# A change to a kernel

A Trainium2 kernel in Tile. Each change is traced through the code before it is run; then its result is given, and at the end why.

## The inputs

From the reference program:

~~~python
D_MODEL = 1024
BATCH = 1
SEQ = 256
DEPTH = 2
N_MIXERS = 2
N_A_LAYERS = (DEPTH + 1) // 2
N_B_LAYERS = DEPTH // 2
N_VRES = max(N_B_LAYERS - 1, 0)
D_FF = 2816
CHUNK = 128
D_SGU = 2 * D_MODEL
SGU_GROUPS = 16
SGU_GROUP_DIM = D_SGU // SGU_GROUPS
RWKV_HEAD = 64
RWKV_HEADS = D_MODEL // RWKV_HEAD
DECAY_LORA = 64
AAA_LORA = 64
MV_LORA = 32
GATE_LORA = 160
GN_EPS = 64e-5
LN_EPS = 1e-5
DN_ALPHA = (2 * DEPTH) ** 0.25
DN_BETA = (8 * DEPTH) ** -0.25
kernel_name = "hybrid_sgu_rwkv7_macaron_deepnorm"
_first_inputs = setup_inputs
_narrow_inputs = setup_inputs
~~~

The reference program's inputs, by name, type and shape:

~~~text
x: float32 [1, 256, 1024]
ln_g: float32 [2, 3, 1024]
ln_b: float32 [2, 3, 1024]
ffn_w_in: float32 [2, 2, 1024, 5632]
ffn_w_out: float32 [2, 2, 2816, 1024]
sgu_w_in: float32 [1, 1024, 4096]
sgu_b_in: float32 [1, 4096]
sgu_ln_g: float32 [1, 2048]
sgu_ln_b: float32 [1, 2048]
sgu_w_sp: float32 [1, 16, 128, 128]
sgu_b_sp: float32 [1, 16, 128]
sgu_w_out: float32 [1, 2048, 1024]
rwkv_mu: float32 [1, 6, 1024]
rwkv_w_rkv: float32 [1, 3, 1024, 1024]
rwkv_w0: float32 [1, 1024]
rwkv_w1: float32 [1, 1024, 64]
rwkv_w2: float32 [1, 64, 1024]
rwkv_a0: float32 [1, 1024]
rwkv_a1: float32 [1, 1024, 64]
rwkv_a2: float32 [1, 64, 1024]
rwkv_v0: float32 [0, 1024]
rwkv_v1: float32 [0, 1024, 32]
rwkv_v2: float32 [0, 32, 1024]
rwkv_g1: float32 [1, 1024, 160]
rwkv_g2: float32 [1, 160, 1024]
rwkv_k_k: float32 [1, 1024]
rwkv_k_a: float32 [1, 1024]
rwkv_r_k: float32 [1, 16, 64]
rwkv_gn_g: float32 [1, 1024]
rwkv_gn_b: float32 [1, 1024]
rwkv_w_o: float32 [1, 1024, 1024]
~~~

## The kernel

This version passes the check below. Parts that the changes do not touch are left out, as marked.

~~~python
import contextlib
import math
import numpy as np
import concourse.bacc as bacc
import concourse.bass as bass
import concourse.tile as tile
from concourse import mybir
from concourse.bass_utils import run_bass_kernel_spmd
F32 = mybir.dt.float32
F32R = mybir.dt.float32r
AF = mybir.ActivationFunctionType
ALU = mybir.AluOpType
AX = mybir.AxisListType
PSUM = bass.MemoryType.PSUM
DRAM = bass.MemoryType.DRAM
PE = mybir.EngineType.PE
SP = mybir.EngineType.SP
ENG = {PE, SP}
P = 128
D = 1024
DFF = 2816
NB = DFF // 256
DSGU = 2048
ALPHA = 4 ** 0.25
LN_EPS = 1e-5
GN_EPS = 64e-5
KAPPA = math.exp(-0.5)
NH = 16
LOAD_AHEAD = 8
SPLIT_AHEAD = 5
NOSYNC = mybir.DependencyInfo(mybir.DependencyClass.NoSync, mybir.DependencyReason.DATA)
ONCE = {"mu", "muT", "bsp", "bspT", "wc"}
N_RAW, N_W, N_WX, N_S4 = 4, 4, 6, 22
AHEAD = 4
def consts():
    i = np.arange(P)
    same = (i[:, None] // 64) == (i[None, :] // 64)
    tri = (same & (i[:, None] <= i[None, :])).astype(np.float32)
    s, t = (i % 64)[:, None], np.arange(64)[None, :]
    mask = np.concatenate([(s < t), (s <= t)], 1).astype(np.float32)
    return {
        "c_ident": np.eye(P, dtype=np.float32),
        "c_tri": tri, "c_mask": mask,
        "c_one": np.ones((1, D), np.float32),
        "c_eye32": np.eye(32, dtype=np.float32).reshape(1, 1024),
    }
class Stream:
    def __init__(self, tc, raw, wh, wl):
        self.tc, self.nc, self.raw, self.wh, self.wl = tc, tc.nc, raw, wh, wl
        self.units, self.loaded, self.done = [], [], []
        self.last, self.shut, self.native = {}, [], set()
        self.ext, self.turn, self.top = None, 0, -1
        self.ring = [None] * (N_W + N_WX)
    def add(self, parts):
        self.units.append(parts)
        return len(self.units) - 1
# ... lines 57 to 65 left out
    def load(self, now, upto=None):
        while len(self.loaded) < (upto or len(self.units)):
# ... lines 68 to 71 left out
            t = self.raw.tile([P, 1024], F32, tag="raw", name=f"raw{v}")
# ... lines 73 to 75 left out
    def advance(self, now, ahead, upto=None):
# ... lines 77 to 80 left out
        while len(self.done) < min(n, self.top + 1 + ahead, len(self.loaded)):
# ... lines 82 to 92 left out
            h = hp.tile([P, 1024], F32R, tag=f"wh{t}", name=f"wh{u}", bufs=1)
            l = lp.tile([P, 1024], F32R, tag=f"wl{t}", name=f"wl{u}", bufs=1)
# ... lines 95 to 100 left out
    def get(self, i):
        return self.done[i]
class Builder:
# ... lines 104 to 116 left out
    def extra(self, kind):
        if self.ext:
            self.ext.close()
        self.ext = contextlib.ExitStack()
        pool = self.ext.enter_context(self.tc.tile_pool(name="ext" + kind, bufs=1, reuse_waits="tile"))
        self.ws.ext = pool if kind == "w" else None
        self.xpool = pool if kind == "s" else None
    def op(self, fn, *keys):
        self.ops.append((fn, keys, self.ahead))
    def flush(self):
        if self.late:
            self.op(self.late)
        self.late = None
    def after(self, inst, other):
        self.tc.add_manual_dep(inst.ins, other.ins.name, NOSYNC, reason="slot")
    def w(self, key):
        return self.ws.get(self.uid[key])
    def run(self, first):
        for i, (_, keys, _) in enumerate(self.ops):
            for k in keys:
                if k not in self.uid:
                    self.uid[k] = self.ws.add(self.defs[k])
                    if k[0] in self.native:
                        self.ws.native.add(self.uid[k])
                self.ws.last[self.uid[k]] = i
        self.ws.load(-1, 2)
        first()
        for i, (fn, keys, ahead) in enumerate(self.ops):
            self.ws.advance(i - 1, ahead, max((self.uid[k] for k in keys), default=None))
            fn()
    def s4(self, name, dt=F32, x=False):
        self.n += 1
        if x:
            return self.xpool.tile([P, 1024], dt, tag="s4x", name=f"{name}_{self.n}", bufs=2 * N_WX)
        return self.sp.tile([P, 1024], dt, tag="s4", name=f"{name}_{self.n}")
    def small(self, name, shape, dt=F32, bufs=2):
        return self.sm.tile(shape, dt, tag=name, name=name, bufs=1 if name in ONCE or name[-1] in "01" else bufs)
    def bank(self, pool, tag, name):
        return pool.tile([P, 512], F32, tag=tag, name=name)
    def mmb(self):
        return self.bank(self.mmp, "mm", "mm")
    def tpb(self):
        return self.bank(self.tp, "tp", "tp")
    def accb(self):
        return self.bank(self.accp, "acc", "acc")
    def mm3(self, out, lh, ll, rh, rl, start, stop):
        mm = self.nc.tensor.matmul
        i = mm(out, lhsT=lh, rhs=rh, start=start, stop=False)
        mm(out, lhsT=lh, rhs=rl, start=False, stop=False)
        mm(out, lhsT=ll, rhs=rh, start=False, stop=stop)
        return i
    def split(self, h, l, src):
        self.nc.scalar.copy(h, src)
        self.nc.vector.tensor_tensor(l, src, h.bitcast(F32), op=ALU.subtract)
    def transpose8(self, src, evac, qs=(0, 1)):
        for q in qs:
            ps = self.tpb()
            for j in range(4):
                k = q * 4 + j
                self.nc.tensor.transpose(ps[:, j * P:(j + 1) * P], src[:, k * P:(k + 1) * P], self.ident)
            evac(q, ps)
    def to_cm(self, src):
        h, l = self.s4("xh", F32R), self.s4("xl", F32R)
        def evac(q, ps):
            s = slice(q * 512, q * 512 + 512)
            self.split(h[:, s], l[:, s], ps)
        self.transpose8(src, evac)
        return h, l
    def bcast(self, src, name):
        t = self.s4(name)
        self.nc.sync.dma_start(t, src.partition_broadcast(P))
        return t
    def load_gb(self, i, j):
        return self.bcast(self.a["ln_g"][i, j], "lng"), self.bcast(self.a["ln_b"][i, j], "lnb")
    def rsqrt(self, v, w):
        rs = self.small("rs", [P, w])
        self.nc.gpsimd.tensor_tensor(rs, v, self.mhalf[:, :w], op=ALU.pow)
        return rs
    def moments(self, st, eps):
        nc = self.nc
        mv = self.small("mv", [P, 2])
        nc.vector.bn_aggr(mv, st)
        ve = self.small("ve", [P, 1])
        nc.vector.tensor_scalar(ve, mv[:, 1:2], eps, None, op0=ALU.add)
        return mv, self.rsqrt(ve, 1)
    def affine(self, y, mv, rs, g, b, out):
        nc = self.nc
        nc.vector.scalar_tensor_tensor(y, y, mv[:, 0:1], g, op0=ALU.subtract, op1=ALU.mult)
        nc.vector.scalar_tensor_tensor(out, y, rs, b, op0=ALU.mult, op1=ALU.add)
    def layer_norm(self, acc, x, c, gb, store=None):
        nc = self.nc
        y = self.s4("y")
        st = self.small("st", [P, 2, 6])
        for n in range(2):
            s = slice(n * 512, n * 512 + 512)
            nc.vector.scalar_tensor_tensor(y[:, s], acc[n], c, x[:, s], op0=ALU.mult, op1=ALU.add)
            nc.vector.bn_stats(st[:, n, :], y[:, s])
        mv, rs = self.moments(st, LN_EPS / (ALPHA * ALPHA))
        xn = self.s4("x")
        for n in range(2):
            s = slice(n * 512, n * 512 + 512)
            self.affine(y[:, s], mv, rs, gb[0][:, s], gb[1][:, s], xn[:, s])
            if store is not None:
                nc.sync.dma_start(store[:, s], xn[:, s])
# ... lines 221 to 233 left out
    def def_cols(self, key, src, cols):
        v = src.rearrange("(k p) f -> p k f", p=P)
        w = 512 // len(cols)
        for u in range(4):
            parts = []
            for i, c in enumerate(cols):
                parts.append((
                    lambda t, i=i, w=w: t.rearrange("p (k g f) -> p k g f", k=2, f=w)[:, :, i, :],
                    v[:, 2 * u:2 * u + 2, c:c + w]))
            self.defs[key, u] = parts
    def keys(self, key):
        return [(key, u) for u in range(4)]
    def def_rows(self, key, src):
        self.defs[key] = [(lambda t: t, src)]
    def proj_both(self, key, xs, done, between=None):
        st = {}
        def go(m, us):
            def f():
                if m not in st:
                    st[m] = self.mmb()
                self.proj(st[m], m, xs()[m], key, us)
                if us[-1] == 3:
                    done(m, st[m])
            return f
# ... lines 258 to 262 left out
        st = {}
        def go(us):
            def f():
                if not st:
                    st[0] = self.mmb()
                self.proj(st[0], m, xs()[m], key, us)
                if us[-1] == 3:
                    done(m, st[0])
            return f
# ... lines 272 to 275 left out
    def ffn(self, i, j, S, hooks=(), store=None):
# ... lines 277 to 284 left out
        st = {"xs": [None, None], "h": {}, "hT": {}, "n": [0, 0]}
        def cm(m):
            def f():
                st["xs"][m] = self.to_cm(S["x"][m])
            return f
        def start():
            st["acc"] = [[self.accb() for n in range(2)] for m in range(2)]
        def done(c):
            def f(m, ps):
                if c not in st["h"]:
                    st["h"][c] = self.s4("h")
                hb = st["h"][c]
                o = m * 512
                nc.scalar.activation(hb[:, o + 256:o + 512], ps[:, 0:256], AF.Silu)
                nc.vector.tensor_tensor(hb[:, o:o + 256], hb[:, o + 256:o + 512], ps[:, 256:512], op=ALU.mult)
            return f
        def T(c):
            def f():
                ps = self.tpb()
                for m in range(2):
                    for k in range(2):
                        o = (k * 2 + m) * P
                        hh = m * 512 + k * P
                        nc.tensor.transpose(ps[:, o:o + P], st["h"][c][:, hh:hh + P], self.ident)
                t = self.s4("hT", F32R)
                self.split(t[:, 0:512], t[:, 512:1024], ps)
                st["hT"][c] = t
            return f
        def O(c, m, ns=(0, 1)):
            def f():
                t = st["hT"][c]
                us = [self.w((tag, "o", c, k)) for k in range(2)]
                for n in ns:
                    s = slice(n * 512, n * 512 + 512)
                    for k in range(2):
                        wh, wl = us[k]
                        o = (k * 2 + m) * P
                        self.mm3(st["acc"][m][n], t[:, o:o + P], t[:, 512 + o:512 + o + P], wh[:, s], wl[:, s],
                                 c == 0 and k == 0, c == NB - 1 and k == 1)
            self.op(f, *[(tag, "o", c, k) for k in range(2)])
        def ln(m):
            def f():
                S["x"][m] = self.layer_norm(st["acc"][m], S["x"][m], 0.5 / ALPHA, st["gb"], store and store[m])
            return f
        def gb():
            st["gb"] = self.load_gb(i, 2 * j)
        xs = lambda: st["xs"]
        if not self.late:
            self.ahead = 0
        self.op(start)
        self.op(cm(0))
        self.ahead = AHEAD
        self.flush()
        self.proj_seq((tag, "i", 0), 0, xs, done(0))
        self.proj_seq((tag, "i", 1), 0, xs, done(1), {1: [cm(1)]})
# ... lines 340 to 342 left out
        for c in range(2, NB):
            if c == 4:
                self.op(gb)
            if hooks and c in (NB - 5, NB - 3):
                self.op(hooks[c == NB - 3])
# ... lines 348 to 354 left out
        L = NB - 1
# ... lines 356 to 365 left out
    def sgu(self, S):
# ... lines 367 to 375 left out
        st = {"xs": [None, None], "p": {}, "pT": {}, "u": {}, "n": [0, 0], "bc": {}}
        def cm(m):
            def f():
                st["xs"][m] = self.to_cm(S["x"][m])
            return f
        def start():
            st["v"] = [[self.s4("vz") for h in range(2)] for m in range(2)]
            st["bv"] = [self.bcast(bin_[DSGU + h * D:DSGU + (h + 1) * D], "bv") for h in range(2)]
            st["vst"] = [self.small(f"vst{m}", [P, 4, 6]) for m in range(2)]
# ... lines 385 to 395 left out
        def start3():
            st["g"] = [self.bcast(a["sgu_ln_g"][0, h * D:(h + 1) * D], "slg") for h in range(2)]
            st["b"] = [self.bcast(a["sgu_ln_b"][0, h * D:(h + 1) * D], "slb") for h in range(2)]
        def start4():
            st["bu"] = [self.bcast(bin_[h * D:(h + 1) * D], "bu") for h in range(2)]
            st["acc"] = [[self.accb() for n in range(2)] for m in range(2)]
        def vdone(p):
            def f(m, ps):
                h, s = p // 2, slice((p % 2) * 512, (p % 2) * 512 + 512)
                v = st["v"][m][h][:, s]
                nc.vector.tensor_tensor(v, ps, st["bv"][h][:, s], op=ALU.add)
                nc.scalar.activation(v, v, AF.Gelu)
                nc.vector.bn_stats(st["vst"][m][:, p, :], v)
            return f
        def vln(m, h):
            def f():
                if h == 0:
                    st["vmom", m] = self.moments(st["vst"][m], LN_EPS)
                mv, rs = st["vmom", m]
                v = st["v"][m][h]
                self.affine(v, mv, rs, st["g"][h], st["b"][h], v)
            return f
        def wspT(h):
            def f():
                def evac(q, ps):
                    nc.scalar.copy(st["wT"][h][:, q * 512:q * 512 + 512], ps)
                self.transpose8(st["wsp"][h], evac)
            return f
        def bspT():
            ps = self.tpb()
            nc.tensor.transpose(ps[:, :16], st["bsn"], self.ident[:16, :16])
            st["bsp"] = self.small("bspT", [P, 16])
            nc.vector.tensor_copy(st["bsp"], ps[:, :16])
        def udone(p):
            def f(m, ps):
                if (p, 0) not in st["u"]:
                    t = self.s4("u")
                    for mm in range(2):
                        st["u"][p, mm] = t[:, mm * 512:mm * 512 + 512]
                u = st["u"][p, m]
                h, s = p // 2, slice((p % 2) * 512, (p % 2) * 512 + 512)
                nc.vector.tensor_tensor(u, ps, st["bu"][h][:, s], op=ALU.add)
                nc.scalar.activation(u, u, AF.Gelu)
            return f
        def M(p):
            def f():
                for m in range(2):
                    ps = self.tpb()
                    for i in range(4):
                        g = 4 * p + i
                        o = slice((g % 8) * P, (g % 8) * P + P)
                        nc.tensor.matmul(ps[:, i * P:i * P + P], lhsT=st["wT"][g // 8][:, o],
                                         rhs=st["v"][m][g // 8][:, o], start=True, stop=True)
                    for i in range(4):
                        g = 4 * p + i
                        s = slice(i * P, i * P + P)
                        u = st["u"][p, m][:, s]
                        nc.vector.scalar_tensor_tensor(u, ps[:, s], st["bsp"][:, g:g + 1], u,
                                                       op0=ALU.add, op1=ALU.mult)
            return f
        def T(p):
            def f():
                for m in range(2):
                    ps = self.tpb()
                    for i in range(4):
                        nc.tensor.transpose(ps[:, i * P:i * P + P], st["u"][p, m][:, i * P:i * P + P], self.ident)
                    t = self.s4("pT", F32R)
                    self.split(t[:, 0:512], t[:, 512:1024], ps)
                    st["pT"][p, m] = t
            return f
        def O(p, i, m):
            def f():
                t = st["pT"][p, m]
                n0 = st["n"][m]
                wh, wl = self.w(("so", 4 * p + i))
                for n in range(2):
                    s = slice(n * 512, n * 512 + 512)
                    self.mm3(st["acc"][m][n], t[:, i * P:i * P + P], t[:, 512 + i * P:512 + i * P + P],
                             wh[:, s], wl[:, s], n0 == 0, n0 == 15)
                st["n"][m] += 1
            self.op(f, ("so", 4 * p + i))
        def ln(m):
            def f():
                S["x"][m] = self.layer_norm(st["acc"][m], S["x"][m], 1.0 / ALPHA, st["gb"])
            return f
        def gb():
            st["gb"] = self.load_gb(0, 1)
        xs = lambda: st["xs"]
        self.op(start)
        self.op(cm(0))
        self.flush()
        self.proj_seq(("sv", 0), 0, xs, vdone(0))
        self.op(start2)
# ... lines 489 to 500 left out
        def group(p, m_, t_):
            for i in range(4):
                O(p, i, 0)
                O(p, i, 1)
                if i == 0:
                    self.op(m_)
                if i == 2:
                    self.op(t_)
        group(0, M(1), T(1))
        self.proj_both(("su", 3), xs, udone(3), {1: [M(2)], 3: [T(2)]})
        self.op(gb)
        self.ahead = 99
        group(1, M(3), T(3))
# ... lines 514 to 528 left out
    def rwkv(self, S):
        nc = self.nc
        a = {k[5:]: v for k, v in self.a.items() if k.startswith("rwkv_")}
        V, G, A = nc.vector, nc.gpsimd, nc.scalar
        mm = nc.tensor.matmul
        rw = lambda n, h, m: ("rw", n, h, m if {(n, 0), (n, 1)} & NATIVE else 0)
        for n in range(3):
            for h in range(2):
                for m in range(2):
                    self.def_cols(rw(n, h, m), a["w_rkv"][0, n], [h * 512])
                    if (n, m) in NATIVE:
                        self.native.add(rw(n, h, m))
        for k in range(8):
            self.def_rows(("rwo", k), a["w_o"][0, k * P:(k + 1) * P, :])
        st = {"xs": {}, "E": {}, "kk": [None, None], "kp": [None, None], "a": [None, None],
              "R": [None, None], "KB": [None] * 4, "KBT": {}, "A": {}, "VU": [None] * 4, "vb": [None, None],
              "sg": [None, None], "Y": {}, "o": {}, "xf": [None, None], "xx": [None, None]}
        def loads():
            mu = st["mu"] = self.small("mu", [48, P])
            nc.sync.dma_start(mu, a["mu"][0].rearrange("n (k p) -> (n k) p", p=P))
            w = st["w1a1"] = self.s4("w1a1")
            w4 = w.rearrange("p (k i e) -> p k i e", k=8, i=2)
            for i, n in enumerate(("w1", "a1")):
                nc.sync.dma_start(w4[:, :, i, :], a[n][0].rearrange("(k p) e -> p k e", p=P))
            for n, b0 in (("w2", "w0"), ("a2", "a0")):
                t = self.s4(n)
                nc.sync.dma_start(t[:64, :], a[n][0])
                nc.sync.dma_start(t[64:65, :], a[b0])
                st[n] = t
        def start():
            mu, w = st["mu"], st["w1a1"]
            w4 = w.rearrange("p (k i e) -> p k i e", k=8, i=2)
            ps = self.tpb()
            nc.tensor.transpose(ps[:, :48], mu, self.ident[:48, :48])
            muT = self.small("muT", [P, 48])
            V.tensor_copy(muT, ps[:, :48])
            wm = self.s4("w1a1m")
            wm4 = wm.rearrange("p (k i e) -> p k i e", k=8, i=2)
            for k in range(8):
                for i in range(2):
                    c = (3 + i) * 8 + k
                    A.activation(wm4[:, k, i, :], w4[:, k, i, :], AF.Copy, scale=muT[:, c:c + 1])
            st["mu"], st["w1a1"] = muT, (w, wm)
        def lora_g():
            st["g1"] = []
            for q in range(2):
                t = self.s4("g1")
                nc.sync.dma_start(t[:, :640].rearrange("p (k e) -> p k e", k=4),
                                  a["g1"][0, q * 512:q * 512 + 512, :].rearrange("(k p) e -> p k e", p=P))
                st["g1"].append(t)
        def lora_g2():
            t = self.s4("g2")
            nc.sync.dma_start(t, a["g2"][0, 0:P, :])
            t2 = self.s4("g2b")
            nc.sync.dma_start(t2[:32, :], a["g2"][0, P:160, :])
            st["g2"] = (t, t2)
        def params(*names):
            def f():
                for n in names:
                    src = a[n][0].rearrange("h j -> (h j)") if n == "r_k" else a[n][0]
                    st[n] = self.bcast(src, n)
            return f
        half = lambda q: slice(q * 512, q * 512 + 512)
        def cm(m, q):
            def f():
                if q == 0:
                    st["xf"][m], st["xx"][m] = self.s4("xf"), self.s4("xx")
                xf, xx = st["xf"][m], st["xx"][m]
                self.transpose8(S["x"][m], lambda q, ps: A.copy(xf[:, half(q)], ps), (q,))
                x3 = xf.rearrange("p (k t) -> p k t", k=8)
                d3 = xx.rearrange("p (k t) -> p k t", k=8)
                k = slice(q * 4, q * 4 + 4)
                V.tensor_tensor(d3[:, k, 1:P], x3[:, k, 0:P - 1], x3[:, k, 1:P], op=ALU.subtract)
                if m == 0:
                    V.tensor_scalar(d3[:, k, 0:1], x3[:, k, 0:1], -1.0, None, op0=ALU.mult)
                else:
                    p3 = st["xf"][0].rearrange("p (k t) -> p k t", k=8)
                    V.tensor_tensor(d3[:, k, 0:1], p3[:, k, P - 1:P], x3[:, k, 0:1], op=ALU.subtract)
            return f
        def mix(n, m, q, out):
            for k in range(4 * q, 4 * q + 4):
                s = slice(k * P, k * P + P)
                V.scalar_tensor_tensor(out[:, s], st["xx"][m][:, s], st["mu"][:, n * 8 + k:n * 8 + k + 1],
                                       st["xf"][m][:, s], op0=ALU.mult, op1=ALU.add)
        def mix_in(n, m, q):
            def f():
                if q == 0:
                    t = st["mix", n, m] = self.s4("mix", x=True)
                    if n > 2 or (n, m) in NATIVE:
                        st["xs"][n, m] = t
                    else:
                        st["xs"][n, m] = self.s4("mh", F32R, x=True), self.s4("ml", F32R, x=True)
                t, xs = st["mix", n, m], st["xs"][n, m]
                mix(n, m, q, t)
                if isinstance(xs, tuple):
                    self.split(xs[0][:, half(q)], xs[1][:, half(q)], t[:, half(q)])
            return f
        def lora1(m):
            def f():
                ps = self.tpb()
                for i, x in enumerate((st["xf"][m], st["xx"][m])):
                    for k in range(8):
                        s = slice(k * P, k * P + P)
                        mm(ps[:, :P], lhsT=st["w1a1"][i][:, s], rhs=x[:, s], start=i + k == 0, stop=i + k == 8)
                th, ah = self.small(f"th{m}", [65, P]), self.small(f"ah{m}", [65, P])
                V.memset(th[64:65, :], 1.0)
                V.memset(ah[64:65, :], 1.0)
                A.activation(th[:64, :], ps[:64, :P], AF.Tanh)
                A.copy(ah[:64, :], ps[64:128, :P])
                st["th", m], st["ah", m] = th, ah
            return f
        def lora2(m, n, name, th):
            def f():
                if n == 0:
                    st[name, m] = self.s4(name)
                ps = self.accb()
                mm(ps, lhsT=st[th, m], rhs=st[name][:65, half(n)], start=True, stop=True)
                A.activation(st[name, m][:, half(n)], ps, AF.Sigmoid)
            return f
        def decay(m, n):
            def f():
                if n == 0:
                    st["E"][m] = [self.s4(e) for e in ("Ep", "Em", "Ex")]
                Ep, Em, Ex = st["E"][m]
                s = half(n)
                ps = self.accb()
                mm(ps, lhsT=self.tri, rhs=st["w2", m][:, s], start=True, stop=True)
                A.activation(Ep[:, s], ps, AF.Exp, scale=-KAPPA)
                A.activation(Em[:, s], ps, AF.Exp, scale=KAPPA)
            return f
        def decay_x(m):
            def f():
                Ep, Em, Ex = st["E"][m]
                for c in range(2):
                    r = c * 64
                    DX.dma_start(Ex[r + 1:r + 64, :], Ep[r:r + 63, :])
                    DX.dma_start(Ex[r:r + 1, :], a_one)
            return f
        def decay_w(m):
            def f():
                if m == 0:
                    st["wc"] = self.small("wc", [P, 4, 8])
                for c in range(2 - m):
                    ch = 2 * m + c
                    DW.dma_start(self.dW[ch:ch + 1, :], st["E"][m][0][c * 64 + 63:c * 64 + 64, :])
                    DW.dma_start(st["wc"][:, ch, :], self.dW[ch].rearrange("(k p) -> p k", p=P))
            return f
        def kdone(h):
            def f(m, ps):
                if h == 0:
                    st["kk"][m], st["kp"][m] = self.s4("kk"), self.s4("kp")
                s = slice(h * 512, h * 512 + 512)
                V.tensor_tensor(st["kk"][m][:, s], ps, st["k_k"][:, s], op=ALU.mult)
                A.copy(st["kp"][m][:, s], ps)
            return f
        heads = lambda t: t.rearrange("p (h j) -> p h j", j=64)
        per_head = lambda t, n=NH: t.unsqueeze(2).broadcast_to([P, n, 64])
        def kprep(m, h):
            def f():
                s = half(h)
                kk, kp, at = st["kk"][m][:, s], st["kp"][m][:, s], st["a2", m][:, s]
                if h == 0:
                    st["sq", m] = self.s4("sq")
                sq = st["sq", m][:, s]
                A.activation(sq, kk, AF.Square)
                ss = self.small("ss", [P, 8])
                V.tensor_reduce(ss, heads(sq), axis=AX.X, op=ALU.add)
                V.tensor_scalar(ss, ss, 1e-24, None, op0=ALU.max)
                rn = self.rsqrt(ss, 8)
                V.scalar_tensor_tensor(sq, at, -1.0, st["k_a"][:, s], op0=ALU.add, op1=ALU.mult)
                V.scalar_tensor_tensor(kp, sq, 1.0, kp, op0=ALU.add, op1=ALU.mult)
                V.tensor_tensor(heads(kk), heads(kk), per_head(rn, 8), op=ALU.mult)
                V.tensor_tensor(at, at, kk, op=ALU.mult)
            return f
        lo, hi = slice(0, 64), slice(64, 128)
        def zb(m, h):
            def f():
                s = half(h)
                Ep, Em, Ex = st["E"][m]
                st["Z", m], st["B", m] = st["kk"][m], st["a2", m]
                kk, bt = st["Z", m][:, s], st["B", m][:, s]
                V.scalar_tensor_tensor(kk, kk, -1.0, Ex[:, s], op0=ALU.mult, op1=ALU.mult)
                V.tensor_tensor(bt, bt, Em[:, s], op=ALU.mult)
            return f
        def kn(m, h):
            def f():
                st["K", m] = st["E"][m][1]
                k = st["K", m][:, half(h)]
                V.tensor_tensor(k, st["kp"][m][:, half(h)], k, op=ALU.mult)
            return f
        def kb(m):
            def f():
                kn, bn = st["K", m], st["B", m]
                k0 = self.s4("KB")
                st["KB"][2 * m] = k0
                G.dma_start(k0[lo, :], kn[lo, :])
                G.dma_start(k0[hi, :], bn[lo, :])
                if m == 0:
                    k1 = self.s4("KB")
                    st["KB"][1] = k1
                    G.dma_start(k1[hi, :], kn[hi, :])
                    G.dma_start(k1[lo, :], bn[hi, :])
            return f
        def rdone(h):
            def f(m, ps):
                if h == 0:
                    st["R"][m] = (st["E"][m][0], self.small(f"bonus{m}", [P, NH]))
                R, bo = st["R"][m]
                rk = self.s4("rk")[:, 0:512]
                s = slice(h * 512, h * 512 + 512)
                V.tensor_tensor(R[:, s], ps, st["E"][m][0][:, s], op=ALU.mult)
                V.tensor_tensor(rk, ps, st["kp"][m][:, s], op=ALU.mult)
                V.tensor_tensor(rk, rk, st["r_k"][:, s], op=ALU.mult)
                V.tensor_reduce(bo[:, h * 8:h * 8 + 8], heads(rk), axis=AX.X, op=ALU.add)
            return f
        def vdone(h):
            def f(m, ps):
                if h == 0:
                    st["vb"][m] = self.s4("vb")
                A.copy(st["vb"][m][:, h * 512:h * 512 + 512], ps)
            return f
        def vu(m, c):
            def f():
                t = st["VU"][2 * m + c] = self.s4("VU")
                r = slice(c * 64, c * 64 + 64)
                A.copy(t[r, :], st["vb"][m][r, :])
            return f
        def bonus(m, n):
            def f():
                if n == 0:
                    st["v", m], st["vb"][m] = st["vb"][m], self.s4("vb")
                v, vb = st["v", m][:, half(n)], st["vb"][m][:, half(n)]
                V.tensor_tensor(heads(vb), heads(v), per_head(st["R"][m][1][:, n * 8:n * 8 + 8], 8), op=ALU.mult)
                V.tensor_tensor(vb, vb, st["gn_b"][:, half(n)], op=ALU.add)
            return f
        def stash(m):
            def f():
                G.dma_start(self.dX[m], S["x"][m])
            return f
        def unstash(m):
            def f():
                S["x"][m] = self.s4("x")
                nc.sync.dma_start(S["x"][m], self.dX[m])
            return f
        def cm_zr(m, z, q):
            def f():
                if z == 0 and q == 0:
                    st["ZR", m] = [self.s4("ZR", x=True) for q in range(2)]
                src = st["R"][m][0] if z else st["Z", m]
                def evac(q, ps):
                    A.copy(st["ZR", m][q].rearrange("p (b c z t) -> p b c z t", b=4, c=2, z=2)[:, :, :, z, :],
                           ps.rearrange("p (b c t) -> p b c t", b=4, c=2))
                self.transpose8(src, evac, (q,))
            return f
        def cm_kb(m, i, q):
            def f():
                if i == 1 and q == 0:
                    st["KBT", m] = [self.s4("KBT") for q in range(2)]
                def evac(q, ps):
                    t = st["KBT", m][q].rearrange("p (b x) -> p b x", b=4)
                    for c in range(2):
                        o = c * P + 64 * (c ^ i)
                        A.copy(t[:, :, o:o + 64], ps.rearrange("p (b x) -> p b x", b=4)[:, :, c * 64:c * 64 + 64])
                self.transpose8(st["KB"[i], m], evac, (q,))
            return f
        def masked(out, ps, mask):
            n = mask.shape[1]
            V.tensor_tensor(out.rearrange("p (h t) -> p h t", t=n), ps.rearrange("p (h t) -> p h t", t=n),
                            mask.unsqueeze(1).broadcast_to([P, 512 // n, n]), op=ALU.mult)
        def ab(m, c):
            def f():
                if c == 0 and m == 0:
                    st["D"], st["Aof"] = self.s4("D"), self.s4("Aof")
                b0 = (m * 16 + c * 8) * 32
                D, Of = (st[k][:, b0:b0 + 256] for k in ("D", "Aof"))
                ps = self.tpb()
                for pr in range(8):
                    for e in range(2):
                        pp = slice(e * 64, e * 64 + 64)
                        o = (pr % 4) * 256 + c * P
                        ob = o + 64 * (1 - c)
                        mm(ps[pp, pr * 64:pr * 64 + 64], lhsT=st["KBT", m][pr // 4][pp, ob:ob + 64],
                           rhs=st["ZR", m][pr // 4][pp, o:o + 64], start=True, stop=True,
                           tile_position=(e * 64, e * 64))
                p3 = ps.rearrange("p (b t) -> p b t", b=8)
                for out, k in ((Of, 32), (D, 0)):
                    V.tensor_tensor(out.rearrange("p (b t) -> p b t", b=8), p3[:, :, k:k + 32],
                                    self.mask[:, k:k + 32].unsqueeze(1).broadcast_to([P, 8, 32]), op=ALU.mult)
                for e in range(2):
                    r = slice(e * 64 + 32, e * 64 + 64)
                    A.copy(D[r, :], Of[r, :])
            return f
        def scores(m, c, q):
            def f():
                ch = 2 * m + c
                if q == 0:
                    st["A"][ch] = [self.s4("A", x=m == 0) for e in range(2)]
                ps = [self.tpb() for e in range(2)]
                for i in range(4):
                    for e in range(2):
                        pp = slice(e * 64, e * 64 + 64)
                        o = i * 256 + c * P
                        mm(ps[e][:, i * P:i * P + P], lhsT=st["KBT", m][q][pp, o:o + P],
                           rhs=st["ZR", m][q][pp, o:o + P], start=True, stop=True, tile_position=(e * 64, 0))
                for e in range(2):
                    masked(st["A"][ch][e][:, q * 512:q * 512 + 512], ps[e], self.mask)
            return f
        def inv_eye():
            st["H"] = self.s4("H")
            nc.sync.dma_start(st["H"], a_eye.partition_broadcast(P))
        def inv_load():
            st["M"] = self.s4("M")
            V.transpose(st["M"].rearrange("p (s t) -> p t s", s=32), st["D"].rearrange("p (b t) -> p t b", b=32))
        def inv_step(s):
            def f():
                if s == 0:
                    st["T1"] = self.small("T1", [P, 256])
                M3, H3 = (st[k].rearrange("p (s t) -> p s t", s=32) for k in "MH")
                n = 31 - s
                hv, tv = H3[:, 0:s + 1, s + 1:32], st["T1"][:, :(s + 1) * n].rearrange("p (s t) -> p s t", t=n)
                V.tensor_tensor(tv, H3[:, 0:s + 1, s:s + 1].broadcast_to([P, s + 1, n]),
                                M3[:, s:s + 1, s + 1:32].broadcast_to([P, s + 1, n]), op=ALU.mult)
                V.tensor_tensor(hv, hv, tv, op=ALU.add)
            return f
        def inv_zero():
            st["Hf"] = [self.s4("Hf", x=True) for m in range(2)]
            for t in st["Hf"]:
                G.memset(t, 0.0)
        def inv_out():
            H = st["H"]
            st["G"] = self.s4("G")
            V.transpose(st["G"].rearrange("p (b s) -> p s b", b=32), H.rearrange("p (s t) -> p s t", s=32))
            st["Hd"] = self.s4("Hd")
            V.transpose(st["Hd"].rearrange("p (b t) -> p t b", b=32), H.rearrange("p (s t) -> p t s", s=32))
        def inv_fill(m):
            def f():
                for blk in (1, 0):
                    for e in range(2):
                        r = slice(e * 64 + blk * 32, e * 64 + blk * 32 + 32)
                        out = st["Hf"][m].rearrange("p (b t) -> p b t", t=64)[r, :, blk * 32:blk * 32 + 32]
                        src = st["Hd"][r, m * 512:m * 512 + 512].rearrange("p (b t) -> p b t", t=32)
                        (A.copy if e else V.tensor_copy)(out, src)
            return f
        def offdiag(m):
            def f():
                if m == 0:
                    st["Q"] = self.s4("Q")
                Q = st["Q"]
                ps = self.tpb()
                for b in range(16):
                    for e in range(2):
                        r0, q0 = e * 64, e * 64 + 32
                        mm(ps[q0:q0 + 32, b * 32:b * 32 + 32], lhsT=st["Aof"][r0:r0 + 32, (m * 16 + b) * 32:(m * 16 + b) * 32 + 32],
                           rhs=st["G"][r0:r0 + 32, (m * 16 + b) * 32:(m * 16 + b) * 32 + 32], start=True, stop=True,
                           tile_position=(r0, q0))
                for e in range(2):
                    q0 = e * 64 + 32
                    A.copy(Q[q0:q0 + 32, m * 512:m * 512 + 512], ps[q0:q0 + 32, :])
            return f
        def offdiag2(m):
            def f():
                Q = st["Q"]
                ps = self.tpb()
                for b in range(16):
                    for e in range(2):
                        q0, d0 = e * 64 + 32, e * 64
                        mm(ps[d0:d0 + 32, b * 32:b * 32 + 32], lhsT=Q[q0:q0 + 32, m * 512 + b * 32:m * 512 + b * 32 + 32],
                           rhs=st["Hd"][q0:q0 + 32, (m * 16 + b) * 32:(m * 16 + b) * 32 + 32], start=True, stop=True,
                           tile_position=(q0, d0))
                for e in range(2):
                    d0 = e * 64
                    (A.copy if e else V.tensor_copy)(
                        st["Hf"][m].rearrange("p (b t) -> p b t", t=64)[d0:d0 + 32, :, 32:64],
                        ps[d0:d0 + 32, :].rearrange("p (b t) -> p b t", t=32))
            return f
        par = lambda h: slice((h % 2) * 64, (h % 2) * 64 + 64)
        col = lambda h: slice((h // 2) * 64, (h // 2) * 64 + 64)
        class Chunk:
            def __init__(c_, ch):
                c_.ch, c_.m, c_.c = ch, ch // 2, ch % 2
                c_.vh = slice(c_.c * 64, c_.c * 64 + 64)
                c_.uh = slice((1 - c_.c) * 64, (1 - c_.c) * 64 + 64)
            def zr(c_, h, z):
                pr = h // 2
                o = (pr % 4) * 256 + c_.c * P + z * 64
                return st["ZR", c_.m][pr // 4][par(h), o:o + 64]
            def at(c_, h, z, rows):
                o = (h // 2) * P + z * 64
                return st["A"][c_.ch][h % 2][rows, o:o + 64]
            def vu(c_, h, rows=slice(None)):
                return st["VU"][c_.ch][rows, h * 64:h * 64 + 64]
            def av(c_):
                ps = self.mmb()
                for h in range(NH):
                    mm(ps[par(h), col(h)], lhsT=c_.at(h, 0, c_.vh), rhs=c_.vu(h, c_.vh), start=True, stop=True,
                       tile_position=(c_.c * 64, (h % 2) * 64))
                X = c_.X = self.small("X", [P, 512])
                A.copy(X, ps)
            def x(c_):
                if c_.ch:
                    ps, S0 = self.mmb(), st["S", c_.ch]
                    for h in range(NH):
                        mm(ps[par(h), col(h)], lhsT=c_.zr(h, 0), rhs=S0[par(h), col(h)], start=True, stop=True,
                           tile_position=((h % 2) * 64, (h % 2) * 64))
                    V.tensor_tensor(c_.X, c_.X, ps, op=ALU.add)
            def rs(c_):
                if c_.c == 0:
                    st["Y"][c_.m] = [self.accb() for e in range(2)]
                if c_.ch:
                    S0 = st["S", c_.ch]
                    for h in range(NH):
                        mm(st["Y"][c_.m][h % 2][c_.vh, col(h)], lhsT=c_.zr(h, 1), rhs=S0[par(h), col(h)],
                           start=h < 2, stop=True, tile_position=((h % 2) * 64, c_.c * 64), skip_group_check=True)
# ... lines 942 to 951 left out
            def s(c_):
# ... lines 953 to 956 left out
                S1 = st["S", c_.ch + 1] = self.small("S", [P, 512])
                wc = st["wc"][:, c_.ch, :].unsqueeze(2).broadcast_to([P, 8, 64])
                s3, p3 = S1.rearrange("p (b i) -> p b i", b=8), ps.rearrange("p (b i) -> p b i", b=8)
                if c_.ch:
                    V.tensor_tensor(S1, ps, st["S", c_.ch], op=ALU.add)
                    V.tensor_tensor(s3, s3, wc, op=ALU.mult)
                else:
                    V.tensor_tensor(s3, p3, wc, op=ALU.mult)
            def y(c_):
                for h in range(NH):
                    mm(st["Y"][c_.m][h % 2][c_.vh, col(h)], lhsT=c_.at(h, 1, slice(None)), rhs=c_.vu(h),
                       start=h < 2 and c_.ch == 0, stop=True, tile_position=(0, c_.c * 64), skip_group_check=True)
        def lora_g1(m):
            def f():
                t = st["xs"][5, m]
                ps = self.tpb()
                for k in range(8):
                    mm(ps[:, :160], lhsT=t[:, k * P:k * P + P], rhs=st["g1"][k // 4][:, (k % 4) * 160:(k % 4) * 160 + 160],
                       start=k == 0, stop=k == 7)
                gs = self.small(f"gs{m}", [P, 160])
                A.activation(gs, ps[:, :160], AF.Sigmoid)
                ps = self.tpb()
                nc.tensor.transpose(ps[:, 0:P], gs[:, 0:P], self.ident)
                nc.tensor.transpose(ps[0:32, P:2 * P], gs[:, P:160], self.ident)
                gT = self.small(f"gT{m}", [P, 2 * P])
                A.copy(gT[:, 0:P], ps[:, 0:P])
                A.copy(gT[0:32, P:2 * P], ps[0:32, P:2 * P])
                st["gT", m] = gT
            return f
        def gate(m, n):
            def f():
                gT = st["gT", m]
                if n == 0:
                    st["g", m] = self.s4("g")
                s = slice(n * 512, n * 512 + 512)
                ps = self.tpb()
                mm(ps, lhsT=gT[:, 0:P], rhs=st["g2"][0][:, s], start=True, stop=False)
                mm(ps, lhsT=gT[0:32, P:2 * P], rhs=st["g2"][1][:32, s], start=False, stop=True)
                A.copy(st["g", m][:, s], ps)
            return f
        def outn(m, e):
            def f():
                if e == 0:
                    st["yc", m], st["on", m] = self.s4("yc"), self.s4("o")
                pe = lambda t: t.rearrange("p (b e j) -> p b e j", b=8, e=2)[:, :, e, :]
                Y = heads(st["Y"][m][e])
                yn, q = pe(st["yc", m]), pe(st["on", m])
                s1 = self.small("sa", [P, 8])
                V.tensor_reduce(s1, Y, axis=AX.X, op=ALU.add)
                V.tensor_scalar(s1, s1, 1.0 / 64, None, op0=ALU.mult)
                V.tensor_tensor(yn, Y, per_head(s1, 8), op=ALU.subtract)
                A.activation(q, yn, AF.Square)
                s2 = self.small("sb", [P, 8])
                V.tensor_reduce(s2, q, axis=AX.X, op=ALU.add)
                V.tensor_scalar(s2, s2, 1.0 / 64, GN_EPS, op0=ALU.mult, op1=ALU.add)
                rs = self.rsqrt(s2, 8)
                V.tensor_tensor(yn, yn, per_head(rs, 8), op=ALU.mult)
            return f
        def outg(m, n):
            def f():
                s = slice(n * 512, n * 512 + 512)
                yn = st["yc", m][:, s]
                V.tensor_tensor(yn, yn, st["gn_g"][:, s], op=ALU.mult)
                V.tensor_tensor(yn, yn, st["vb"][m][:, s], op=ALU.add)
                V.tensor_tensor(st["on", m][:, s], yn, st["g", m][:, s], op=ALU.mult)
            return f
        def out_cm(m, q):
            def f():
                if q == 0:
                    st["o"][m] = self.s4("xh", F32R), self.s4("xl", F32R)
                    st["acc", m] = [self.accb() for n in range(2)]
                h, l = st["o"][m]
                self.transpose8(st["on", m], lambda q, ps: self.split(h[:, half(q)], l[:, half(q)], ps), (q,))
            return f
        def O(k, m):
            def f():
                h, l = st["o"][m]
                wh, wl = self.w(("rwo", k))
                for n in range(2):
                    s = slice(n * 512, n * 512 + 512)
                    self.mm3(st["acc", m][n], h[:, k * P:k * P + P], l[:, k * P:k * P + P], wh[:, s], wl[:, s],
                             k == 0, k == 7)
            return f
        def ln(m):
            def f():
                S["x"][m] = self.layer_norm(st["acc", m], S["x"][m], 1.0 / ALPHA, st["gb"])
            return f
        def gb():
            st["gb"] = self.load_gb(1, 1)
        a_eye, a_one = self.a["c_eye32"][0], self.a["c_one"]
        DX, DW = A, nc.sync
        C = [Chunk(ch) for ch in range(4)]
# ... lines 1049 to 1053 left out
            def f():
                if (key, m) not in acc:
                    acc[key, m] = self.mmb()
                self.proj(acc[key, m], m, st["xs"][n, m], key, us)
                if i == 1:
                    done(m, acc[key, m])
# ... lines 1060 to 1090 left out
        for i in range(31):
            ops[f"i{i}"] = inv_step(i)
        for n in ("k_k", "k_a", "r_k", "gn_b", "gn_g"):
            ops["p:" + n] = params(n)
        ops.update({"iload": inv_load, "ih": inv_eye, "iout": inv_out, "hz": inv_zero, "g1": lora_g, "g2": lora_g2, "gb": gb,
                    "xw": lambda: self.extra("w")})
        def emit(started):
            if not started:
                self.op(loads)
                self.op(start)
            self.ws.shut.append(len(self.ops))
            self.op(lambda: self.extra("s"))
            for t in ORDER.split():
                if t == "flush":
                    self.flush()
                else:
                    self.op(ops[t], *keys.get(t, ()))
            self.late = ops["ln1"]
        return (loads, start), emit
def body(tc, nc, stages, **a):
    with contextlib.ExitStack() as es:
        pool = lambda name, bufs, **k: es.enter_context(tc.tile_pool(name=name, bufs=bufs, **k))
        pools = dict(
            cp=pool("cp", 1), sm=pool("sm", 3),
            wraw=pool("wraw", N_RAW), wwh=pool("wwh", N_W), wwl=pool("wwl", N_W), sp=pool("sp", N_S4),
            accp=pool("accp", 4, space=PSUM), mmp=pool("mmp", 2, space=PSUM), tp=pool("tp", 2, space=PSUM),
        )
        b = Builder(tc, a, pools)
        for n in ("ident", "tri", "mask"):
            setattr(b, n, pools["cp"].tile([P, P], F32, name=n))
        b.mhalf = pools["cp"].tile([P, 16], F32, name="mhalf")
        nc.vector.memset(b.mhalf, -0.5)
        dp = pool("dp", 1, space=DRAM)
        b.dW = dp.tile([4, 1024], F32, name="dW")
        b.dX = dp.tile([2, P, 1024], F32, name="dX")
        x = a["x"].rearrange("b (m p) d -> (b m) p d", p=P)
        o = a["out"].rearrange("b (m p) d -> (b m) p d", p=P)
        S = {"x": []}
        es.enter_context(tc.manual_schedule(engines=ENG))
        for m in range(2):
            S["x"].append(b.s4("x"))
        nc.sync.dma_start(S["x"][0][:, 0:512], x[0][:, 0:512])
        nc.sync.dma_start(b.ident, a["c_ident"])
        nc.sync.dma_start(S["x"][0][:, 512:D], x[0][:, 512:D])
        def rest():
            nc.sync.dma_start(S["x"][1], x[1])
            for n in ("tri", "mask"):
                nc.sync.dma_start(getattr(b, n), a["c_" + n])
        if "rwkv" in stages:
            hooks, emit = b.rwkv(S)
        for s, t in zip(stages, stages[1:] + type(stages)([None])):
            if s[0] == "f":
                b.ffn(int(s[1]), int(s[2]), S, hooks if t == "rwkv" else (), None if t else o)
            elif s == "sgu":
                b.sgu(S)
            else:
                emit(s != stages[0])
        b.flush()
        b.extra("w")
        b.run(rest)
        b.ext.close()
ORDER = """
p:k_k cm00 cm01 l1_0 lw00 mixK00 flush mixK01 K000 K001 cm10 cm11 la00 lw01 dec00 p:k_a dec01 dc0 mixK10 p:gn_g
l1_1 mixV00 la01 la10 lw10 mixK11 K010 kp00 K011 lw11 zb00 kp10 K100 K101 kp01 dec10 zb01 cZ00 K110 hz cB00 dw0
dec11 dc1 K111 zb10 la11 kp11 mixV01 V000 kn10 cB10 mixR00 mixG00 cB01 mixR01 V001 g1 zb11 ih kn11 kn00 cZ01 p:r_k
ab00 R000 mixG01 cZ10 R001 cZ11 cB11 ab01 cR00 mixR10 V100 ab10 ab11 iload i0 i1 i2 i3 R100 i4 i5 cK00 sc000 i6 i7
kn01 R101 dw1 mixV10 cK10 mixV11 mixG10 p:gn_b i8 i9 cR01 V101 i10 i11 cK01 sc001 i12 i13 V010 i14 i15 i16 mixG11 st0
V011 i17 i18 cK11 i19 i20 V110 i21 rs0 kb1 g2 i22 i23 i24 i25 g1_0 i26 i27 kb0 i28 i29 i30 iout V111 vu00 hf0 av0
od0 od1 hf1 sc010 oe0 oe1 mixR11 st1 x0 sc011 u0 vu01 g1_1 gb R010 s0 R011 cR10 av1 vu10 x1 R110 bo00 bo01 u1 rs1 R111
ga00 s1 cR11 sc100 y0 vu11 sc101 y1 av2 ga01 x2 rs2 u2 sc110 un0 on00 on01 og00 y2 bo10 s2 sc111 av3 ga10 og01 x3
rs3 u3 ga11 bo11 y3 oc00 O00 O10 on10 on11 oc01 O20 un1 og10 O30 og11 xw O40 O50 O60 O70 oc10 ln0 oc11 O01 O11 O21
O31 O41 O51 O61 O71
"""
NATIVE = {(0, 0), (0, 1), (2, 0), (2, 1)}
STAGES = ("f00", "sgu", "f01", "f10", "rwkv", "f11")
def kernel(**inputs):
    arrays = {k: np.asarray(v) for k, v in inputs.items()}
    arrays = {k: v for k, v in arrays.items() if v.size}
    arrays.update(consts())
    nc = bacc.Bacc("TRN2", target_bir_lowering=False, num_devices=1)
    aps = {}
    for k, v in arrays.items():
        aps[k] = nc.dram_tensor(k, list(v.shape), mybir.dt.from_np(v.dtype), kind="ExternalInput").ap()
    shape = arrays["x"].shape
    aps["out"] = nc.dram_tensor("out", list(shape), F32, kind="ExternalOutput").ap()
    with tile.TileContext(nc) as tc:
        body(tc, nc, STAGES, **aps)
    r = run_bass_kernel_spmd(nc, [arrays], core_ids=[0])
    return r.results[0]["out"]
~~~

## The check

Each version is built for the chip and then run in the instruction-level simulator with its race detector on. The run must end, and the outputs must be finite and agree with the reference within bounds. A version can fail by a data race, a semaphore race, a deadlock, NaN or inf, wrong values, a read of memory that it has not written, or a refusal by the build. The simulator fills memory that was never written with NaN and refuses most reads of bytes that still belong to an earlier tile. Tile gives a tile its slot at its first write; tiles of one tag take their slots in the order in which the code first writes them, while other ready work may be reordered; a deadlock over slots is found when the kernel is built.

## Change 1, to the kernel above

~~~diff
--- before.py
+++ after.py
@@ -608,8 +608,8 @@
         def mix(n, m, q, out):
             for k in range(4 * q, 4 * q + 4):
                 s = slice(k * P, k * P + P)
-                V.scalar_tensor_tensor(out[:, s], st["xx"][m][:, s], st["mu"][:, n * 8 + k:n * 8 + k + 1],
-                                       st["xf"][m][:, s], op0=ALU.mult, op1=ALU.add)
+                behind(V.scalar_tensor_tensor(out[:, s], st["xx"][m][:, s], st["mu"][:, n * 8 + k:n * 8 + k + 1],
+                                              st["xf"][m][:, s], op0=ALU.mult, op1=ALU.add))
         def mix_in(n, m, q):
             def f():
                 if q == 0:
@@ -736,7 +736,7 @@
                 R, bo = st["R"][m]
                 rk = self.s4("rk")[:, 0:512]
                 s = slice(h * 512, h * 512 + 512)
-                V.tensor_tensor(R[:, s], ps, st["E"][m][0][:, s], op=ALU.mult)
+                behind(V.tensor_tensor(R[:, s], ps, st["E"][m][0][:, s], op=ALU.mult))
                 V.tensor_tensor(rk, ps, st["kp"][m][:, s], op=ALU.mult)
                 V.tensor_tensor(rk, rk, st["r_k"][:, s], op=ALU.mult)
                 V.tensor_reduce(bo[:, h * 8:h * 8 + 8], heads(rk), axis=AX.X, op=ALU.add)
@@ -793,8 +793,8 @@
             return f
         def masked(out, ps, mask):
             n = mask.shape[1]
-            V.tensor_tensor(out.rearrange("p (h t) -> p h t", t=n), ps.rearrange("p (h t) -> p h t", t=n),
-                            mask.unsqueeze(1).broadcast_to([P, 512 // n, n]), op=ALU.mult)
+            behind(V.tensor_tensor(out.rearrange("p (h t) -> p h t", t=n), ps.rearrange("p (h t) -> p h t", t=n),
+                                   mask.unsqueeze(1).broadcast_to([P, 512 // n, n]), op=ALU.mult))
         def ab(m, c):
             def f():
                 if c == 0 and m == 0:
@@ -848,8 +848,11 @@
                 hv, tv = H3[:, 0:s + 1, s + 1:32], st["T1"][:, :(s + 1) * n].rearrange("p (s t) -> p s t", t=n)
                 V.tensor_tensor(tv, H3[:, 0:s + 1, s:s + 1].broadcast_to([P, s + 1, n]),
                                 M3[:, s:s + 1, s + 1:32].broadcast_to([P, s + 1, n]), op=ALU.mult)
-                V.tensor_tensor(hv, hv, tv, op=ALU.add)
-            return f
+                st["step"] = V.tensor_tensor(hv, hv, tv, op=ALU.add)
+            return f
+        def behind(inst):
+            if "step" in st:
+                self.after(inst, st["step"])
         def inv_zero():
             st["Hf"] = [self.s4("Hf", x=True) for m in range(2)]
             for t in st["Hf"]:
@@ -1150,13 +1153,13 @@
         b.run(rest)
         b.ext.close()
 ORDER = """
-p:k_k cm00 cm01 l1_0 lw00 mixK00 flush mixK01 K000 K001 cm10 cm11 la00 lw01 dec00 p:k_a dec01 dc0 mixK10 p:gn_g
-l1_1 mixV00 la01 la10 lw10 mixK11 K010 kp00 K011 lw11 zb00 kp10 K100 K101 kp01 dec10 zb01 cZ00 K110 hz cB00 dw0
+p:k_k cm00 cm01 l1_0 lw00 mixK00 flush mixK01 K000 K001 cm10 cm11 la00 lw01 dec00 p:k_a dec01 dc0 mixK10
+l1_1 mixV00 la01 la10 lw10 mixK11 K010 kp00 K011 lw11 zb00 kp10 K100 st0 K101 st1 kp01 dec10 zb01 cZ00 K110 hz cB00 dw0
 dec11 dc1 K111 zb10 la11 kp11 mixV01 V000 kn10 cB10 mixR00 mixG00 cB01 mixR01 V001 g1 zb11 ih kn11 kn00 cZ01 p:r_k
-ab00 R000 mixG01 cZ10 R001 cZ11 cB11 ab01 cR00 mixR10 V100 ab10 ab11 iload i0 i1 i2 i3 R100 i4 i5 cK00 sc000 i6 i7
-kn01 R101 dw1 mixV10 cK10 mixV11 mixG10 p:gn_b i8 i9 cR01 V101 i10 i11 cK01 sc001 i12 i13 V010 i14 i15 i16 mixG11 st0
-V011 i17 i18 cK11 i19 i20 V110 i21 rs0 kb1 g2 i22 i23 i24 i25 g1_0 i26 i27 kb0 i28 i29 i30 iout V111 vu00 hf0 av0
-od0 od1 hf1 sc010 oe0 oe1 mixR11 st1 x0 sc011 u0 vu01 g1_1 gb R010 s0 R011 cR10 av1 vu10 x1 R110 bo00 bo01 u1 rs1 R111
+ab00 R000 mixG01 cZ10 R001 cZ11 cB11 ab01 cR00 mixR10 ab10 ab11 iload i0 g1_0 i1 i2 R100 mixV10 i3 i4 cK00 sc000 i5 mixV11 i6
+cK10 V100 i7 i8 kn01 i9 V101 i10 i11 i12 i13 R101 dw1 p:gn_b cK01 i14 i15 i16 cR01 V010 i17 i18 i19 i20 i21 sc001 i22 i23
+V011 cK11 i24 i25 rs0 kb1 g2 i26 i27 V110 i28 i29 i30 kb0 iout V111 vu00 hf0 av0
+od0 od1 hf1 sc010 oe0 oe1 mixG10 mixG11 mixR11 x0 sc011 u0 vu01 g1_1 gb p:gn_g R010 s0 R011 cR10 av1 vu10 x1 R110 bo00 bo01 u1 rs1 R111
 ga00 s1 cR11 sc100 y0 vu11 sc101 y1 av2 ga01 x2 rs2 u2 sc110 un0 on00 on01 og00 y2 bo10 s2 sc111 av3 ga10 og01 x3
 rs3 u3 ga11 bo11 y3 oc00 O00 O10 on10 on11 oc01 O20 un1 og10 O30 og11 xw O40 O50 O60 O70 oc10 ln0 oc11 O01 O11 O21
 O31 O41 O51 O61 O71
~~~

### Trace

1. The diff, in order.
   - `mix` wraps its Vector op in `behind(...)`. It writes tag `s4x`.
   - `rdone` wraps its first `tensor_tensor`, which writes `R` in place in `Ep` and reads an `mm` bank.
   - `masked` wraps its op, which reads a `tp` bank and writes an `A` tile.
   - `inv_step` stores its second op in `st["step"]`. `behind` adds a NOSYNC edge through `self.after` once that key exists.
   - `ORDER`: `p:gn_g` goes from the first line to after `gb`. `st0`, `st1` go to around `K101`. `g1_0` goes from after `i25` to after `i0`. `mixG10 mixG11` go to after `oe1`. `V100 V101`, `R101`, `mixV10 mixV11`, `cK10`, `cK01`, `cR01`, `sc001`, `kn01`, `dw1`, `V110` shift among the `i` steps.

2. Names. `behind` is a local of `rwkv`, defined after `mix` and `masked`, but those bodies run only in `run`, after `rwkv` has returned. `mixK00` calls it when `"step"` is absent and nothing is added. `i0` sets the key, and `mixV10` (after `i2`) gets the edge to the add of `i2`. No other printed line uses `st["step"]`.

3. Can the edge make a cycle? `self.after(inst, other)` makes `inst` follow `other`, and `other` is always traced earlier. First trip: `mixV10` behind `i2`. Middle: the `masked` of `sc001` behind `i21`. Last: everything after `iout` behind `i30`. A step needs only `M`, `H` and `T1`: `M` is filled by `iload` from `D`, so by `ab00..ab11`, and `H` by `ih`, all earlier; `T1` is written by the step itself. Every added edge points backward in code order. A cycle would then need a tile whose slot is freed only by later code; steps 5 to 8 count that.

4. Does NOSYNC drop a needed wait? Both ends are on Vector. `mix` writes an `s4x` tile, `rdone` writes `Ep`, `masked` writes `A`; the step writes `H`. No pair shares bytes, so no data dependence is replaced.

5. Slots of `s4x`: `bufs=2 * N_WX` = 12. `NATIVE` holds n = 0 and 2, so R and V mixes take one tile, K takes three, G one, `ZR` two per m, `Hf` two, `A` two per chunk of m = 0.
   - At `K010`: mh/ml of K0 (2), mh/ml of K1 (2), V0: 5.
   - `K101` ends K0; `cZ00` adds 2 and `hz` adds 2: K1 2, V0 1, ZR0 2, Hf 2 = 7.
   - `K111` ends K1: 5. `mixR00`, `mixG00`: 7. `cZ10`: 9. `mixR10`: 10.
   - `g1_0` after `i0` ends G0: 9. `mixV10`: 10.
   - `sc000` adds two A tiles: 12. These are V0, ZR0 x2, Hf x2, R0, ZR1 x2, R1, V1, A x2.

   Exactly full. Does anything allocate before something ends? `mixV11` only fills the second half of V1. `V101` ends V0, `R101` ends R0, `V111` ends V1: 9. `sc010` adds two: 11. `mixG10` adds one: 12. `mixR11` is a second half. No later `x=True` request is printed. It fits because `g1_0` now precedes `sc000` and `mixG10` waits until V0, R0 and V1 end.

6. Does `g1_0` have its inputs? It reads `st["xs"][5, 0]`, written by `mixG00` and `mixG01`, and `st["g1"]`, written by `g1`, all earlier. `gs0`, `gT0` are single tiles written there. It takes two `tp` banks in sequence, each evacuated by ScalarE. `g1_1` reads `xs[5, 1]`, written by `mixG10 mixG11` before it.

7. PSUM tag `mm`, two banks. `R100` opens one and `V100` a second; `V101` closes one after `i9`, `R101` the other after `i13`. Between them come only `mixV10`, `cK00`, `sc000`, `mixV11`, `cK10`, `kn01` and steps, which use `tp` or Vector. `V010`/`V011` and `V110`/`V111` each run with no other `mm` user inside. `av0` comes after `V111`. Peak is two.

8. Tag `s4`, 22 slots. Early stashes let the two `x` tiles end sooner, and `gn_g` starts later: up to three fewer live tiles in the middle part. At `p:gn_b`, `R101` and `kn01` have ended `kp` as in the old text, and `cR01` (which ends `Ep`) comes after it both times. At `V011` (first write of `vb[1]`) `cR01` is already done. After `gb p:gn_g` the live set is the old one, since there `gn_g` was live already. `kb1 g2 kb0` keep their sequence. No point gains a tile.

9. Do the stashes read the right data? `flush` writes `S["x"][1]` through the late LN, `cm10 cm11` read it, and `st1` comes later. `unstash` (`un0`, `un1`) reads `self.dX[m]` on sync after the GpSimd DMA; `dX` is a DRAM pool tile, so Tile tracks that write and read. Nothing reads `S["x"][m]` between stash and unstash; `ln` follows `un`.

10. In-place tiles.
    - `dw1` reads `E[1][0]` before `R011` overwrites it; `R100`/`R101` touch m = 0 only. `dw0` and `dc0` precede `R001`.
    - `kn01` multiplies into `Em` after `zb01` has read it. `cK01` needs that half: `kn01` stands after `i8`, `cK01` after `p:gn_b`. Ordered.
    - `cR01` needs the h = 1 half of `R[0]`, from `R101`; it comes after.
    - `sc001` reads `KBT[0][1]` and `ZR[0][1]`: `cB01`, `cZ01`, `cK01`, `cR01` are all earlier. `cK10` needs `kn10`, earlier.
    - `vu00` reads `vb[0]` after `V001` and `V101`. `V010` follows `mixV11`. `R010` follows `mixR11`.

11. `gn_g` is read first in `og00`, on the `ORDER` line after that of its load. On SP, whose order is fixed, this DMA comes after the `gb` loads; a wait for a slot there depends on earlier code only, by step 8.

12. The weight stream takes the new use order in `run`, which recomputes `uid` and `last`. `advance`, `load` and the key table are partly left out, so their inner slot rules cannot be followed here. V and R units are used in pairs as before.

13. Operands are unchanged in every wrapped op. The Trainium skill's page "PSUM — Partial Sum Buffer" allows at most one PSUM tensor input to a Vector instruction: `masked` and `rdone` have one each.

14. Weighing. The riskiest new access is the first write of the `A` tiles at `sc000`, which brings `s4x` to exactly 12; `g1_0` standing before it closes that. No late operand, extra open bank or backward edge was found. What remains is the unseen stream code. The forecast is that the version builds, ends and agrees.

Verdict before the run: it passes the check (chance of passing: 85 in 100).

### Result

The version deadlocked.

~~~text
DeadlockException: Deadlock detected!
Tile KB_202_6643 (needed by I-6644, InstDMACopy from kernel.py::729) is waiting for a slot of tag 's4' of pool 'sp' (bufs=22); all of that tag's slots are held by Aof_186_6263, Em_154_5916, Ep_167_6105, H_183_6250, KBT_174_6139, KBT_175_6140, KBT_176_6204, KBT_177_6205, KB_198_6614, KB_201_6640, a2_152_5908, g1_181_6244, g1_182_6246, g2_199_6617, g2b_200_6619, gn_b_196_6535, kp_165_6035, r_k_184_6260, vb_180_6238, vb_197_6595, xf_150_5890, xx_151_5891.
If the tiles on a line above must be live at the same time, raise bufs= for their tag or give some of them another tag.
  line 1179, in kernel: with tile.TileContext(nc) as tc:
~~~

## Why change 1 failed

Another version passed the same check. Against the failing version:

~~~diff
--- before.py
+++ after.py
@@ -606,6 +606,12 @@
                     V.tensor_tensor(d3[:, k, 0:1], p3[:, k, P - 1:P], x3[:, k, 0:1], op=ALU.subtract)
             return f
         def mix(n, m, q, out):
+            if n == 5:
+                k3 = lambda t: t[:, half(q)].rearrange("p (k t) -> p k t", k=4)
+                mu = st["mu"][:, n * 8 + 4 * q:n * 8 + 4 * q + 4].unsqueeze(2).broadcast_to([P, 4, P])
+                G.tensor_tensor(k3(out), k3(st["xx"][m]), mu, op=ALU.mult)
+                G.tensor_tensor(out[:, half(q)], out[:, half(q)], st["xf"][m][:, half(q)], op=ALU.add)
+                return
             for k in range(4 * q, 4 * q + 4):
                 s = slice(k * P, k * P + P)
                 behind(V.scalar_tensor_tensor(out[:, s], st["xx"][m][:, s], st["mu"][:, n * 8 + k:n * 8 + k + 1],
@@ -1154,12 +1160,12 @@
         b.ext.close()
 ORDER = """
 p:k_k cm00 cm01 l1_0 lw00 mixK00 flush mixK01 K000 K001 cm10 cm11 la00 lw01 dec00 p:k_a dec01 dc0 mixK10
-l1_1 mixV00 la01 la10 lw10 mixK11 K010 kp00 K011 lw11 zb00 kp10 K100 st0 K101 st1 kp01 dec10 zb01 cZ00 K110 hz cB00 dw0
+l1_1 mixV00 la01 la10 lw10 mixK11 K010 kp00 K011 lw11 zb00 kp10 K100 st0 K101 st1 kp01 dec10 zb01 cZ00 K110 cB00 dw0
 dec11 dc1 K111 zb10 la11 kp11 mixV01 V000 kn10 cB10 mixR00 mixG00 cB01 mixR01 V001 g1 zb11 ih kn11 kn00 cZ01 p:r_k
-ab00 R000 mixG01 cZ10 R001 cZ11 cB11 ab01 cR00 mixR10 ab10 ab11 iload i0 g1_0 i1 i2 R100 mixV10 i3 i4 cK00 sc000 i5 mixV11 i6
-cK10 V100 i7 i8 kn01 i9 V101 i10 i11 i12 i13 R101 dw1 p:gn_b cK01 i14 i15 i16 cR01 V010 i17 i18 i19 i20 i21 sc001 i22 i23
+ab00 R000 mixG01 cZ10 R001 cZ11 cB11 ab01 cR00 mixR10 ab10 ab11 iload i0 mixG10 mixG11 g1_0 i1 i2 R100 mixV10 i3 i4 cK00 sc000 i5 mixV11 i6
+cK10 V100 i7 i8 kn01 i9 V101 i10 i11 i12 i13 R101 dw1 cK01 i14 i15 i16 cR01 hz V010 i17 i18 i19 i20 i21 sc001 g1_1 i22 mixR11 i23
 V011 cK11 i24 i25 rs0 kb1 g2 i26 i27 V110 i28 i29 i30 kb0 iout V111 vu00 hf0 av0
-od0 od1 hf1 sc010 oe0 oe1 mixG10 mixG11 mixR11 x0 sc011 u0 vu01 g1_1 gb p:gn_g R010 s0 R011 cR10 av1 vu10 x1 R110 bo00 bo01 u1 rs1 R111
+od0 od1 hf1 sc010 oe0 oe1 x0 sc011 u0 p:gn_b vu01 gb R010 s0 p:gn_g R011 cR10 av1 vu10 x1 R110 bo00 bo01 u1 rs1 R111
 ga00 s1 cR11 sc100 y0 vu11 sc101 y1 av2 ga01 x2 rs2 u2 sc110 un0 on00 on01 og00 y2 bo10 s2 sc111 av3 ga10 og01 x3
 rs3 u3 ga11 bo11 y3 oc00 O00 O10 on10 on11 oc01 O20 un1 og10 O30 og11 xw O40 O50 O60 O70 oc10 ln0 oc11 O01 O11 O21
 O31 O41 O51 O61 O71
~~~

The rule is the one stated under "The check": tiles of one tag are first written in code order. The message adds that all 22 `s4` slots are held.

The waiting tile is the second one of `kb0`, `k1 = self.s4("KB")`: counted from the diff's line numbers, line 729 is `G.dma_start(k1[hi, :], kn[hi, :])`. `KB_198` fits `kb1`, and `KB_201` the first of `kb0`. `Em_154` and `a2_152` cannot end until that copy is made. `H_183` waits for `iout`, whose `G` and `Hd` need `s4` slots behind it.

`xf_150` and `xx_151` directly precede `a2_152`, as `cm10 cm11` directly precede `la00` in `ORDER`, whereas `cm00` comes before `lw00`; so they are `cm10`'s. The change put `mixG10 mixG11` after `sc010`. `mixG10` first-writes an `s4x` tile, in order behind the two `A` tiles of `sc010`. `sc010` follows `od0` on the manually scheduled tensor queue, and `od0` reads `G`. The circle closes.

In the passing kernel those mixes stood earlier, and the late `mixR11` claims no new tile, so Vector could run it early and free `xf` and `xx`. That leaves 21 held, `gn_g` included, and the `KB` tile is the 22nd. The change removes `gn_g` and keeps two: 21 - 1 + 2 = 22, and a 23rd is needed.

The repair's `ORDER` moves `mixG10 mixG11`, `mixR11` and `g1_1` before `kb0`, and `p:gn_b` after it: five fewer holders, a cure.

On a chip. The build stops while the instructions are being ordered, so no program exists and nothing reaches a chip.

The trace in hindsight. Step 8 went wrong: "No point gains a tile." It counted what the earlier stashes and the later `gn_g` release, but never listed the readers of `xf` and `xx` of m = 1. With `mixG10 mixG11` after `oe1`, both tiles stay live through `kb0`. Writing out the `s4` holders at the second `KB` gives the 22 of the message.

Step 5 correctly saw that `mixG10` takes a new `s4x` tile after the two of `sc010`, yet did not ask what that order does to `s4`. That coupling is the fault: `mixR11`, also late in the old text, could run early, whereas `mixG10` could not.

Step 11 leans on step 8 for its "depends on earlier code only"; the reason given fails, though `mixG10` does stand before `gb p:gn_g`, so that the wait which failed is the one at `kb0`, on later code. Step 14 inherits the error: it names `s4x` at `sc000` as the riskiest point, and its forecast is false. Step 3 left the slot question to these counts; its finding on the NOSYNC edges stands, since they are not needed to explain the stop.

To carry over. When a reordering moves the last reader of a tile later, list the live tiles of the source's tag at each first write it passes. If that reader also first-writes a tile of another tag, check whether its place in that tag's order ties it to work still waiting for the first tag.
